# A change to a kernel

A Trainium2 kernel in Tile. Each change is traced through the code before it is run; then its result is given, and at the end why.

## The inputs

From the reference program:

~~~python
D_MODEL = 1024
BATCH = 1
SEQ = 512
DEPTH = 1
MIX_WIDTH = D_MODEL
GLA_HEADS = 4
GLA_DV = MIX_WIDTH // 2 // GLA_HEADS
GLA_DK = GLA_DV // 2
GLA_GATE_RANK = 16
GLA_GATE_NORM = 16.0
GLA_CHUNK = 64
SWA_HEAD_DIM = 64
SWA_Q_HEADS = MIX_WIDTH // 2 // SWA_HEAD_DIM
SWA_KV_HEADS = 2
SWA_BLOCK = 128
SWA_WINDOW = 128
REL_BUCKETS = 32
REL_MAX_DIST = 128
D_FF = 4 * D_MODEL
NORM_EPS = 1e-6
COL_SIZES = (
    GLA_HEADS * GLA_DK,
    GLA_HEADS * GLA_DK,
    GLA_HEADS * GLA_DV,
    GLA_HEADS * GLA_DV,
    2 * GLA_GATE_RANK,
    SWA_Q_HEADS * SWA_HEAD_DIM,
    SWA_KV_HEADS * SWA_HEAD_DIM,
    SWA_KV_HEADS * SWA_HEAD_DIM,
)
IN_COLS = int(sum(COL_SIZES))
SPLITS = [int(s) for s in np.cumsum(COL_SIZES)[:-1]]
DEPTH_2 = 2
HEAD_DIM = 64
Q_HEADS = 8
KV_HEADS = 2
GROUP = Q_HEADS // KV_HEADS
ATTN_WIDTH = Q_HEADS * HEAD_DIM
KV_WIDTH = KV_HEADS * HEAD_DIM
WINDOW = 128
BLOCK = 128
POOL_WIDTH = D_MODEL - ATTN_WIDTH
POOL_WINDOWS = (2, 4, 8, 16)
CONV_K = 31
def setup_inputs(seed=0):
    out = dict(first_inputs(seed))
    for name, value in second_inputs(seed + 1).items():
        if name != "x":
            out[name + "_2"] = value
    return out
def setup_inputs(seed=0):
    import zlib
    import numpy as np
    out = dict(_drawn_inputs(seed))
    spreads = {}
    factors = {'gla_norm': 2.888,
     'swa_sink': 64.0,
     'norm_mix_post': 2.937,
     'norm_mlp_pre': 10.244,
     'norm_mlp_post': 13.203,
     'a_sinks_2': 24.874,
     'c_dw_b_2': 15.511,
     'c_ln_b_2': 48.02,
     'pre_norm_2': 2.671,
     'post_norm_2': 11.351,
     'b_pool_scale_2': 3.141,
     'c_ln_g_2': 18.327}
    for name, (base, spread) in spreads.items():
        noise = np.random.default_rng([zlib.crc32(name.encode()), seed]).standard_normal(out[name].shape)
        drawn = base * np.exp(spread * noise) if base else spread * noise
        out[name] = __import__('jax').numpy.asarray(drawn.astype(out[name].dtype))
    for name, factor in factors.items():
        out[name] = (out[name] * factor).astype(out[name].dtype)
    return out
~~~

## The kernel

This version passes the check below. Parts that the changes do not touch are left out, as marked.

~~~python
from contextlib import ExitStack, contextmanager, nullcontext
import concourse.bass as bass
import concourse.tile as tile
from concourse import mybir
from concourse._compat import with_exitstack
F32 = mybir.dt.float32
F32R = mybir.dt.float32r
U32 = mybir.dt.uint32
AF = mybir.ActivationFunctionType
ALU = mybir.AluOpType
AX = mybir.AxisListType
PSUM = bass.MemoryType.PSUM
DRAM = bass.MemoryType.DRAM
T = 512
D = 1024
EPS = 1e-6
PARTS = ((0, 256), (256, 256))
PE_BLOCK, N_PE = 7, 16
LN_STEPS = 2
EARLY = 4
FULL, HA, HB = (0, 512), (0, 256), (256, 256)
CONV_AFTER = {0: ((0, *FULL, 31),), 1: ((1, *FULL, 0),), 2: ((2, *FULL, 6),), 3: ((3, *FULL, 0),), 4: ((4, *FULL, 31),), 5: ((5, *FULL, 0),), 6: (), 7: ()}
CONV_A = ((6, *HA, 31), (7, *HA, 0))
CONV_B = ((6, *HB, 31), (7, *HB, 0))
DONE = (0,1,2,3,4,5,6,7)
LO = [(0, 0)] * 12
POOL_LO = (1, 3)
LO_MLP = [(0, 0), (1, 1)]
LO_EVEN = [(1, 1), (1, 1)]
TP, PR = 14, 3
PRIO = 1000
PRIO2 = 2500
PRIO0 = 1000
C_IDENT, C_MF, C_MB, C_EDGE, C_SCAN = 0, 128, 256, 384, 448
C_CONST = 960
C_ALIBI = 2048
PSUM_BANKS = {"acc": 2, "s": 2, "tp": 2, "o": 1, "m": 1}
class Net:
    def __init__(self, ctx, tc):
        self.tc, self.nc = tc, tc.nc
        p = lambda name, bufs, **kw: ctx.enter_context(tc.tile_pool(name=name, bufs=bufs, **kw))
        self.const = p("const", 1)
        self.big = p("big", 13)
        self.wp = p("wp", 3)
        self.whp = p("whp", 4)
        self.tp = p("tp", TP)
        self.sqp = p("sqp", 2)
        self.prp = p("prp", PR)
        self.small = p("small", 4)
        self.dram = p("dram", 1, space=DRAM)
        self.psp = {t: p("ps_" + t, n, space=PSUM) for t, n in PSUM_BANKS.items()}
    def b8(self, dt=F32, name="b8"):
        return self.big.tile([128, 4, T], dt, tag="b8", name=name)
    def t2(self, shape=(128, T), dt=F32, name="t2"):
        return self.tp.tile(list(shape), dt, tag="t2", name=name)
    def ps(self, tag, shape=(128, T), name=None):
        return self.psp[tag].tile(list(shape), F32, tag=tag, name=name or "ps_" + tag)
    def xbuf(self):
        return Act([self.b8(F32R, "xh0"), self.b8(F32R, "xh1")], [self.b8(F32R, "xl0"), self.b8(F32R, "xl1")])
    def warm(self, func, after):
        with self.tc.issue_after(after.ins):
            self.nc.scalar.activation(out=self.idle, in_=self.eps, func=func)
    def split_into(self, hi, lo, src):
        nc = self.nc
        nc.scalar.activation(out=hi, in_=src, func=AF.Copy)
        nc.vector.tensor_tensor(out=lo, in0=src, in1=hi.bitcast(F32), op=ALU.subtract)
    def unit(self, loads, width=256, paired=False, dst=None, lo_eng=None, prio=PRIO):
        nc = self.nc
        ctx = self.tc.high_priority(prio) if prio else nullcontext()
        with ctx:
            n = 1024 // width
            raw = self.wp.tile([128, n, width], F32, tag="w", name="w")
            for d, src in loads(raw):
                nc.sync.dma_start(out=d, in_=src)
            if dst is None:
                dst = [(self.whp.tile([128, n, width], F32R, tag="wh", name="wh"),
                        self.whp.tile([128, n, width], F32R, tag="wl", name="wl"))]
            n //= len(dst)
            for d, (hi, lo) in enumerate(dst):
                rw = raw[:, d * n:(d + 1) * n]
                if paired:
                    split = lambda t, f: [t.rearrange(f, v=2, j=2)[:, :, :, i, :] for i in range(2)]
                    rv = split(rw, "p k (v j d) -> p k v j d")
                    hv, lv = (split(t, "p k (j v d) -> p k v j d") for t in (hi, lo))
                else:
                    rv, hv, lv = [rw], [hi], [lo]
                for r, h, l in zip(rv, hv, lv):
                    nc.scalar.activation(out=h, in_=r, func=AF.Copy)
                    (lo_eng or nc.vector).tensor_tensor(out=l, in0=r, in1=h.bitcast(F32), op=ALU.subtract)
        return [(hi[:, k, :], lo[:, k, :]) for hi, lo in dst for k in range(n)]
    def slab(self, *args, **kw):
        return [u for us in self.slab_steps(*args, **kw) for u in us]
    def slab_steps(self, w, c0, r0=0, width=256, rows="n", cols="n", dst=(None, None), lo=(0, 0), prio=PRIO):
        for kh in range(2):
            a = r0 + kh * 512
            def loads(raw, kh=kh, a=a):
                if rows == f"m{kh}":
                    for kv in range(2):
                        yield raw[kv * 64:(kv + 1) * 64], w[
                            a + kv * 256:a + (kv + 1) * 256, c0:c0 + width
                        ].rearrange("(j d) c -> d j c", d=64)
                elif cols == "p":
                    for kv in range(2):
                        yield raw[:, :, kv * 128:(kv + 1) * 128], w[
                            a:a + 512, c0 + kv * 256:c0 + kv * 256 + 128
                        ].rearrange("(k p) c -> p k c", p=128)
                else:
                    yield raw, w[a:a + 512, c0:c0 + width].rearrange("(k p) c -> p k c", p=128)
            yield self.unit(loads, width, cols == "p", dst[kh], self.nc.gpsimd if lo[kh] else None, prio)
    def fm(self, us, i, x, t0=0, nt=T, width=128, tag="acc"):
        nc = self.nc
        ps = self.ps(tag, [width, nt])
        n = 0
        for k, (hi, lo) in enumerate(us):
            xh, xl = x.hi(k, t0, nt), x.lo(k, t0, nt)
            for a, b in ((hi, xh), (hi, xl), (lo, xh)):
                nc.tensor.matmul(out=ps, lhsT=a[:, i * width:(i + 1) * width], rhs=b, start=n == 0, stop=n == 23)
                n += 1
        return ps
    def tm(self, us, x, tb, width=256):
        nc = self.nc
        ps = self.ps("acc", [128, width])
        n = 0
        for k, (hi, lo) in enumerate(us):
            xh, xl = x.hi(k, tb * 128, 128), x.lo(k, tb * 128, 128)
            for a, b in ((xh, hi), (xh, lo), (xl, hi)):
                nc.tensor.matmul(out=ps, lhsT=a, rhs=b, start=n == 0, stop=n == 23)
                n += 1
        return ps
class Act:
    def __init__(self, h, l):
        self.h, self.l = h, l
    def hi(self, k, t0=0, nt=T):
        return self.h[k // 4][:, k % 4, t0:t0 + nt]
    def lo(self, k, t0=0, nt=T):
        return self.l[k // 4][:, k % 4, t0:t0 + nt]
class InOrder:
    def __init__(self, tc):
        self.tc, self.last = tc, {}
    @contextmanager
    def __call__(self):
        traced = self.tc.nc.cur_bb.bb.instructions
        n = len(traced)
        yield
        for ins in traced[n:]:
            if ins.engine not in (mybir.EngineType.DVE, mybir.EngineType.Activation):
                continue
            if ins.engine in self.last:
                self.tc.add_manual_dep(ins, self.last[ins.engine], mybir.DependencyInfo(
                    mybir.DependencyClass.NoSync, mybir.DependencyReason.DATA), reason="issue order")
            self.last[ins.engine] = ins.name
class Norm:
    def __init__(self, net, eng=None, tag="sq"):
        self.net, self.acc, self.seen = net, net.t2(name="nacc"), set()
        self.eng, self.tag = eng or net.nc.vector, tag
    def add(self, src, t0, nt):
        net, nc = self.net, self.net.nc
        acc = self.acc[:, t0:t0 + nt]
        first = [p for p in PARTS if t0 <= p[0] < t0 + nt and p not in self.seen]
        self.seen.update(first)
        if first:
            nc.scalar.activation(out=acc, in_=src, func=AF.Square)
        else:
            sq = net.sqp.tile([128, nt], F32, tag=self.tag, name="sq")
            nc.scalar.activation(out=sq, in_=src, func=AF.Square)
            self.eng.tensor_tensor(out=acc, in0=acc, in1=sq, op=ALU.add)
    def finish(self, t0, nt):
        st = colsum(self.net, [self.acc[:, t0:t0 + nt]], nt)
        return spread(self.net, rsqrt_cols(self.net, st, nt // 128, 1.0 / D), nt)
def colsum(net, srcs, nt, tag="m"):
    nc = net.nc
    n = nt // 128
    st = net.ps(tag, [128, n], name="st")
    for i in range(n):
        for j, src in enumerate(srcs):
            nc.tensor.matmul(out=st[:, i:i + 1], lhsT=src[:, i * 128:(i + 1) * 128], rhs=net.ones[:, 0:1],
                             start=j == 0, stop=j == len(srcs) - 1)
    return st
def rsqrt_cols(net, src, n, scale, tag="r"):
    nc = net.nc
    r = net.small.tile([128, n], F32, tag=f"{tag}{n}", name="r")
    for i, (d, s) in enumerate([(r[:, i:i + 1], s) for i, s in enumerate(src)] if isinstance(src, list) else [(r, src)]):
        net.last_root = nc.scalar.activation(out=d, in_=s, func=AF.Sqrt, scale=scale, bias=net.eps[:, 0:1])
    nc.vector.reciprocal(out=r, in_=r)
    return r
def spread(net, r, nt, tag="tp"):
    nc = net.nc
    rb = net.ps(tag, [128, nt], name="rb")
    for i in range(nt // 128):
        net.last = nc.tensor.matmul(out=rb[:, i * 128:(i + 1) * 128], lhsT=r[:, i:i + 1].to_broadcast([128, 128]),
                         rhs=net.ident, start=True, stop=True)
    return rb
def attention(net, q, kt, v, bias, sink, nsink, span, done):
    nc = net.nc
    def scores(n, kv):
        kb0, kb1 = max(0, n - 1), min(3, n + 1) if span == 3 else n
        off = (kb0 - (n - 1)) * 128
        w = (kb1 - kb0 + 1) * 128
        r = slice(kv * 64, kv * 64 + 64)
        nm, den, es = (net.small.tile([128, 4], F32, tag=t, name=t) for t in ("nm", "den", "es"))
        ls = []
        for j in range(4):
            s = net.ps("s", [128, w])
            nc.tensor.matmul(out=s, lhsT=q[r, j, n * 128:(n + 1) * 128], rhs=kt[r, kb0 * 128:kb0 * 128 + w],
                             start=True, stop=True)
            l = net.t2([128, w], name="l")
            hd = kv * 4 + j
            nc.vector.tensor_tensor_reduce(out=l, in0=s, in1=bias[kv][:, j, off:off + w], scale=-1.0,
                                           scalar=nsink[:, hd:hd + 1], op0=ALU.add, op1=ALU.min,
                                           accum_out=nm[:, j:j + 1])
            nc.scalar.activation(out=l, in_=l, func=AF.Exp, scale=-1.0, bias=nm[:, j:j + 1],
                                 accum_out=den[:, j:j + 1])
            ls.append(l)
        nc.vector.tensor_tensor(out=es, in0=nm, in1=sink[:, kv * 4:kv * 4 + 4], op=ALU.add)
        nc.scalar.activation(out=es, in_=es, func=AF.Exp)
        return ls, den, es, kb0, w
    def sums(n, kv, o, st):
        ls, den, es, kb0, w = st
        r = slice(kv * 64, kv * 64 + 64)
        nc.vector.tensor_tensor(out=den, in0=den, in1=es, op=ALU.add)
        nc.vector.reciprocal(out=den, in_=den)
        for j in range(4):
            nc.vector.tensor_scalar(out=ls[j], in0=ls[j], scalar1=den[:, j:j + 1], scalar2=None, op0=ALU.mult)
        for i in range(w // 128):
            tps = net.ps("tp", [128, 4, 128])
            for j in range(4):
                nc.tensor.transpose(tps[:, j, :], ls[j][:, i * 128:(i + 1) * 128], net.ident)
            pt = net.t2([128, 4, 128], name="pt")
            if i % 2:
                nc.vector.tensor_copy(out=pt, in_=tps)
            else:
                nc.scalar.activation(out=pt, in_=tps, func=AF.Copy)
            nc.tensor.matmul(out=o[r, :], lhsT=v[:, kb0 + i, r], rhs=pt.rearrange("p j q -> p (j q)"),
                             start=i == 0, stop=i == w // 128 - 1)
    units = [(n, kv) for n in range(4) for kv in range(2)]
    st = scores(*units[0])
    yield
    o = None
    for i, (n, kv) in enumerate(units):
        nxt = scores(*units[i + 1]) if i < 7 else None
        yield
        if kv == 0:
            o = net.ps("o")
        sums(n, kv, o, st)
        if kv == 1:
            done(n, o.rearrange("p (j q) -> p j q", j=4))
        yield
        st = nxt
class Side:
    def __init__(self):
        self.q = []
    def add(self, gen):
        self.q.append(gen)
    def step(self, n=1):
        while n > 0 and self.q:
            try:
                next(self.q[0])
                n -= 1
            except StopIteration:
                self.q.pop(0)
    def drain(self):
        self.step(1 << 30)
def weave(main, side, per):
    due = 0.0
    for step in main:
        step()
        due += per
        while due >= 1.0:
            next(side, None)
            due -= 1.0
    for _ in side:
        pass
@with_exitstack
def net_kernel(ctx: ExitStack, tc: tile.TileContext, a, consts, onehot, out):
    nc = tc.nc
    net = Net(ctx, tc)
    const, small = net.const, net.small
    sync, pool = nc.sync, nc.gpsimd
    al = slice(0, 128)
    cs = const.tile([128, C_CONST], F32, name="cs")
    x_t = [net.b8(name="x_t"), net.b8(name="x_t")]
    x_d = a["x"][0]
    xv = [x_t[tb // 2].rearrange("p a t -> p (a t)")[:, (tb % 2) * D:(tb % 2 + 1) * D] for tb in range(4)]
# ... lines 284 to 288 left out
    rows0 = net.t2([8, 128], name="rows0")
    sync.dma_start(out=cs[:, C_IDENT:C_IDENT + 128], in_=consts[:, C_IDENT:C_IDENT + 128])
    sync.dma_start(out=rows0, in_=names[0][1].rearrange("o (k p) -> (o k) p", p=128))
    w_in = a["w_in"][0]
    for tb in range(2):
        sync.dma_start(out=xv[tb], in_=x_d[tb * 128:(tb + 1) * 128, :])
    net.ident = cs[:, C_IDENT:C_IDENT + 128]
    mask_f = cs[:, C_MF:C_MF + 128].bitcast(U32).unsqueeze(1).to_broadcast([128, 4, 128])
    mask_b = cs[:, C_MB:C_MB + 128].bitcast(U32).unsqueeze(1).to_broadcast([128, 4, 128])
    scan_m = cs[:, C_SCAN:C_SCAN + T]
    edge = cs[:, C_EDGE:C_EDGE + 64].rearrange("p (g t) -> p g t", g=4)
    net.ones = const.tile([128, 2], F32, name="ones")
    nc.vector.memset(net.ones, 1.0)
    net.eps = const.tile([128, 1], F32, name="eps")
    nc.vector.memset(net.eps, EPS)
    net.idle = const.tile([128, 1], F32, name="idle")
    vec = const.tile([128, 96], F32, name="vec")
    col = {nm: i * 8 for i, (nm, _) in enumerate(names)}
    g = lambda nm, k: vec[:, col[nm] + k:col[nm] + k + 1]
    pscale = lambda k: vec[:, 80 + k:81 + k]
    gateb = lambda h: vec[:, 84 + h:85 + h]
    vps = net.ps("m", [128, 8], name="vps0")
    nc.tensor.transpose(vps, rows0, net.ident[0:8, 0:8])
    nc.vector.tensor_copy(out=vec[:, 0:8], in_=vps)
    bias_t = const.tile([128, 8 * 384], F32, name="bias_t")
    ss = const.tile([128, 4], F32, name="ss")
    X = net.xbuf()
    first = InOrder(tc)
    def turn(tbs, tags):
        xp = [net.ps(t, [128, 2, 256], name="xT") for t in tags]
        for i, tb in enumerate(tbs):
            for k in range(8):
                nc.tensor.transpose(xp[k // 2][:, k % 2, i * 128:(i + 1) * 128], xv[tb][:, k * 128:(k + 1) * 128],
                                    net.ident)
        return xp
    def halves(xp, j, t0):
        src, ks = xp[j], (2 * j, 2 * j + 1)
        for i, k in enumerate(ks):
            nc.scalar.activation(out=X.hi(k, t0, 256), in_=src[:, i, :], func=AF.Copy, scale=g("norm_mix_pre", k))
        for i, k in enumerate(ks):
            nc.vector.scalar_tensor_tensor(out=X.lo(k, t0, 256), in0=src[:, i, :], scalar=g("norm_mix_pre", k),
                                           in1=X.hi(k, t0, 256).bitcast(F32), op0=ALU.mult, op1=ALU.subtract)
    def squares(tb):
        nc.scalar.activation(out=bias_t[:, (tb % 3) * D:(tb % 3 + 1) * D], in_=xv[tb], func=AF.Square,
                             accum_out=ss[:, tb:tb + 1])
    with first():
        squares(0)
        squares(1)
    us_kv = net.slab(w_in, 2080, prio=0)
    rel = const.tile([33, 8], F32, name="rel")
    nc.vector.memset(rel, -1e30)
    sync.dma_start(out=rel[0:32, :], in_=a["rel_bias"])
    oh = net.t2([33, 512], name="oh")
    sync.dma_start(out=oh, in_=onehot)
    lps = net.ps("acc", [8, 512], name="lps")
    nc.tensor.matmul(out=lps, lhsT=rel, rhs=oh, start=True, stop=True)
    line = net.t2([8, 512], name="line")
    nc.vector.tensor_copy(out=line, in_=lps)
    line_d = net.dram.tile([8, 512], F32, name="line_d")
    pool.dma_start(out=line_d, in_=line)
    bias = [bias_t[:, kv * 1536:(kv + 1) * 1536].rearrange("p (j s) -> p j s", j=4) for kv in range(2)]
    for tb in range(2, 4):
        sync.dma_start(out=xv[tb], in_=x_d[tb * 128:(tb + 1) * 128, :])
    xp = turn((0, 1), ("tp", "tp", "o", "m"))
    for j in range(4):
        halves(xp, j, 0)
    xp = turn((2, 3), ("acc", "acc", "tp", "tp"))
    kv_ps = [net.fm(us_kv, i, X, 0, 256, tag="s") for i in range(2)]
    for j in range(4):
        halves(xp, j, 256)
    kv_ps += [net.fm(us_kv, i, X, 256, 256, tag=t) for i, t in enumerate(("o", "m"))]
    us_q = []
    for step in net.slab_steps(w_in, 1568, cols="p", prio=0):
        us_q += step
    squares(2)
    squares(3)
    ld = line_d[:]
    for kv in range(2):
        pool.dma_start(out=bias[kv], in_=bass.AP(ld.tensor, ld.offset + kv * 2048, [[1, 128], [512, 4], [1, 384]]))
    r0 = const.tile([128, 4], F32, name="r0")
    nc.scalar.activation(out=r0, in_=ss, func=AF.Sqrt, scale=1.0 / D, bias=net.eps[:, 0:1])
    nc.vector.reciprocal(out=r0, in_=r0)
    rbp = spread(net, r0, T)
    rb = net.t2(name="rb0")
    nc.scalar.activation(out=rb, in_=rbp, func=AF.Copy)
    rows = net.t2([88, 128], name="rows")
    for i, (nm, ap) in enumerate(names[1:]):
        pool.dma_start(out=rows[i * 8:(i + 1) * 8, :], in_=ap.rearrange("o (k p) -> (o k) p", p=128))
    pool.dma_start(out=rows[72:76, :], in_=a["b_pool_scale_2"][0:1, :].rearrange("o (k p) -> (o k) p", p=128))
    pool.dma_start(out=rows[76:80, 0:64], in_=a["b_gate_fwd"][0:1, :].rearrange("o (h p) -> (o h) p", p=64))
    pool.dma_start(out=rows[76:80, 64:128], in_=a["b_gate_bwd"][0:1, :].rearrange("o (h p) -> (o h) p", p=64))
    vps = net.ps("tp", [128, 80], name="vps")
    nc.tensor.transpose(vps, rows[0:80, :], net.ident[0:80, 0:80])
    nc.vector.tensor_copy(out=vec[:, 8:88], in_=vps)
    def sinks(ap, nm):
        s = const.tile([128, 8], F32, name=nm)
        pool.dma_start(out=s, in_=ap.to_broadcast([128, 8]))
        ns = const.tile([128, 8], F32, name=nm + "n")
        nc.vector.tensor_scalar(out=ns, in0=s, scalar1=-1.0, scalar2=None, op0=ALU.mult)
        return s, ns
    sink1, nsink1 = sinks(a["swa_sink"][0:1, :], "sk1")
    gnorm = const.tile([128, 128], F32, name="gnorm")
    pool.dma_start(out=gnorm, in_=a["gla_norm"][0:1, :].to_broadcast([128, 128]))
    taps = const.tile([128, 8, 32], F32, name="taps")
    wg = net.t2([32, 4, 128], name="wg")
    pool.memset(wg, 0.0)
    pool.dma_start(out=wg[0:16, :, 0:64], in_=a["w_gate_up_fwd"][0].rearrange("r (h d) -> r h d", h=4))
    last = pool.dma_start(out=wg[16:32, :, 64:128], in_=a["w_gate_up_bwd"][0].rearrange("r (h d) -> r h d", h=4))
    with tc.issue_after(last.ins):
        pool.dma_start(out=cs[:, 128:C_CONST], in_=consts[:, 128:C_CONST])
    def scaled(dst, ps, t0=0, nt=T, scale=None, mul=None):
        m = (mul if mul is not None else rb)[:, t0:t0 + nt]
        if scale is None:
            nc.vector.tensor_tensor(out=dst, in0=ps, in1=m, op=ALU.mult)
        else:
            nc.vector.scalar_tensor_tensor(out=dst, in0=ps, scalar=scale, in1=m, op0=ALU.mult, op1=ALU.mult)
    def v_tok(vt):
        vps = net.ps("tp", [128, 4, 128], name="vps")
        for tb in range(4):
            nc.tensor.transpose(vps[:, tb, :], vt[:, tb * 128:(tb + 1) * 128], net.ident)
        v = net.t2([128, 4, 128], name="vs")
        nc.scalar.activation(out=v, in_=vps, func=AF.Copy)
        return v
    kt, vt = net.t2(name="kt"), net.t2(name="vt")
    for i, ps in enumerate(kv_ps):
        t0 = i // 2 * 256
        scaled((kt, vt)[i % 2][:, t0:t0 + 256], ps, t0, 256)
    q = net.b8(name="q_s")
    back = lambda t: t.rearrange("p (n c) -> p n c", c=128)
    for sl in range(2):
        us = us_q if sl == 0 else net.slab(w_in, 1568 + 128, cols="p")
        for j in range(2):
            ps = net.fm(us, j, X)
            nc.vector.scalar_tensor_tensor(out=back(q[:, sl * 2 + j, :])[:, :, ::-1], in0=back(ps), scalar=0.125,
                                           in1=back(rb), op0=ALU.mult, op1=ALU.mult)
    v = v_tok(vt)
    M = net.xbuf()
    def done1(n, o):
        tt = slice(n * 128, n * 128 + 128)
        o = o[:, :, ::-1]
        nc.scalar.activation(out=M.h[1][:, :, tt], in_=o, func=AF.Copy)
        nc.vector.tensor_tensor(out=M.l[1][:, :, tt], in0=o, in1=M.h[1][:, :, tt].bitcast(F32), op=ALU.subtract)
    q_g, k_g, b_g = net.b8(name="q_g"), net.b8(name="k_g"), net.b8(name="b_g")
    dec = const.tile([128, 4, 8], F32, name="dec")
    def gates():
        with tc.high_priority(PRIO):
            zraw = net.wp.tile([128, 8, 32], F32, tag="w", name="zraw")
            sync.dma_start(out=zraw, in_=w_in[:, 1536:1568].rearrange("(k p) c -> p k c", p=128))
            zh = net.whp.tile([128, 8, 32], F32R, tag="wh", name="zh")
            zl = net.whp.tile([128, 8, 32], F32R, tag="wl", name="zl")
            net.split_into(zh, zl, zraw)
        zu = [(zh[:, k, :], zl[:, k, :]) for k in range(8)]
        z = net.t2([32, T], name="z")
        nc.vector.tensor_tensor(out=z, in0=net.fm(zu, 0, X, width=32), in1=rb[0:32, :], op=ALU.mult)
        es = []
        for h in range(4):
            gp = net.ps(("tp", "tp", "m", "o")[h], name="gp")
            nc.tensor.matmul(out=gp, lhsT=wg[:, h, :], rhs=z, start=True, stop=True)
            e = net.t2(name="e")
            nc.scalar.activation(out=e, in_=gp, func=AF.Abs, bias=gateb(h))
            nc.vector.tensor_scalar(out=b_g[:, h, :], in0=gp, scalar1=gateb(h), scalar2=0.0, op0=ALU.add, op1=ALU.min)
            es.append(e)
        for e in es:
            nc.scalar.activation(out=e, in_=e, func=AF.Exp, scale=-1.0)
        for e in es:
            nc.scalar.activation(out=e, in_=e, func=AF.Ln, bias=1.0)
        for h in range(4):
            b = b_g[:, h, :]
            nc.vector.tensor_tensor(out=es[h], in0=b, in1=es[h], op=ALU.subtract)
            for rr, st_ in ((slice(0, 64), 1), (slice(64, 128), -1)):
                nc.vector.tensor_tensor_scan(out=b[rr, ::st_], data0=scan_m[rr], data1=es[h][rr, ::st_], initial=0.0,
                                             op0=ALU.mult, op1=ALU.add)
    def qk(c0, dst, scale):
        us = []
        def block(j):
            if not us:
                us.extend(net.slab(w_in, c0))
            ps = net.fm(us, j, X)
            t = net.t2(name="qk")
            scaled(t, ps, scale=scale)
            for i in range(2):
                for o in range(2):
                    nc.scalar.activation(out=dst[o * 64:o * 64 + 64, 2 * j + i, :], in_=t[i * 64:i * 64 + 64, :],
                                         func=AF.Copy)
        return [lambda j=j: block(j) for j in range(2)]
    main = [gates] + qk(256, k_g, None) + qk(0, q_g, 0.125)
    weave(main, attention(net, q, kt, v, bias, sink1, nsink1, 3, done1), 3.4)
    va = net.b8(name="va")
    ga = net.b8(name="ga")
    o_g = net.b8(name="o_g")
    oss = const.tile([128, 16], F32, name="oss")
    am = [net.t2([128, 4, 128], name=f"am{d}") for d in range(2)]
    Sh = [net.t2([128, 4, 128], name=f"S{i}") for i in range(2)]
    S = lambda rr, c: Sh[c // 4][rr, c % 4, :]
    for t in am + Sh:
        pool.memset(t, 0.0)
    chunks = lambda t: t.rearrange("p (c t) -> p c t", c=8)
    def gla():
        hs = {}
        def decays(h):
            b = b_g[:, h, :]
            b3 = chunks(b)
            d_ = dec[:, h, :]
            nc.scalar.activation(out=d_[0:64, :], in_=b3[0:64, :, 63], func=AF.Exp, scale=1.0 / 16)
            nc.scalar.activation(out=d_[64:128, :], in_=b3[64:128, :, 0], func=AF.Exp, scale=1.0 / 16)
            ki, qd, ks = net.t2(name="ki"), net.t2(name="qd"), net.t2(name="ks")
            nc.scalar.activation(out=ki, in_=b, func=AF.Exp, scale=-1.0 / 16)
            nc.scalar.activation(out=qd, in_=b, func=AF.Exp, scale=1.0 / 16)
            nc.vector.tensor_tensor(out=ki, in0=ki, in1=k_g[:, h, :], op=ALU.mult)
            nc.vector.tensor_tensor(out=ks.rearrange("p (c t) -> p c t", c=8), in0=chunks(ki),
                                    in1=d_.unsqueeze(2).to_broadcast([128, 8, 64]), op=ALU.mult)
            nc.vector.tensor_tensor(out=qd, in0=qd, in1=q_g[:, h, :], op=ALU.mult)
            kps = net.ps("tp", [128, 4, 128], name="kps")
            for tb in range(4):
                nc.tensor.transpose(kps[:, tb, :], ks[:, tb * 128:(tb + 1) * 128], net.ident)
            kst = net.t2([128, 4, 128], name="kst")
            nc.scalar.activation(out=kst, in_=kps, func=AF.Copy)
            hs[h] = ki, qd, kst
        def states(h):
            ki, qd, kst = hs[h]
            d_ = dec[:, h, :]
            ds = []
            for hf in range(2):
                dp = net.ps("s", [128, 4, 128], name="dp")
                for i in range(4):
                    c = i * 2 + hf
                    rr = slice((c % 2) * 64, (c % 2) * 64 + 64)
                    nc.tensor.matmul(out=dp[:, i, :], lhsT=kst[rr, c // 2, :], rhs=va[rr, c // 2, h * 128:(h + 1) * 128],
                                     start=True, stop=True)
                ds.append(dp)
            for step in range(7):
                for lo_, c, d in ((0, step, 1), (64, 7 - step, -1)):
                    rr = slice(lo_, lo_ + 64)
                    src = ds[c % 2][rr, c // 2, :]
                    if step == 0:
                        nc.scalar.activation(out=S(rr, c + d), in_=src, func=AF.Copy)
                    else:
                        nc.vector.scalar_tensor_tensor(out=S(rr, c + d), in0=S(rr, c), scalar=d_[rr, c:c + 1],
                                                       in1=src, op0=ALU.mult, op1=ALU.add)
            for d, mask in enumerate((mask_f, mask_b)):
                rr = slice(d * 64, d * 64 + 64)
                ap_ = net.ps("tp", [128, 4, 128], name="ap")
                for tb in range(4):
                    tt = slice(tb * 128, tb * 128 + 128)
                    nc.tensor.matmul(out=ap_[:, tb, :], lhsT=ki[rr, tt], rhs=qd[rr, tt], start=True, stop=True)
                nc.vector.copy_predicated(out=am[d], mask=mask, data=ap_)
        def outs(h):
            ki, qd, kst = hs.pop(h)
            vh = lambda tb: va[:, tb, h * 128:(h + 1) * 128]
            op_ = net.ps("o", [128, 4, 128], name="op")
            for tb in range(4):
                nc.tensor.matmul(out=op_[:, tb, :], lhsT=am[0][:, tb, :], rhs=vh(tb), start=True, stop=False)
                nc.tensor.matmul(out=op_[:, tb, :], lhsT=am[1][:, tb, :], rhs=vh(tb), start=False, stop=False)
                for i in range(2):
                    c = tb * 2 + i
                    nc.tensor.matmul(out=op_[i * 64:i * 64 + 64, tb, :], lhsT=qd[:, c * 64:c * 64 + 64], rhs=S(al, c),
                                     start=False, stop=True)
            sq = net.t2([128, 4, 128], name="sqo")
            nc.scalar.activation(out=sq, in_=op_, func=AF.Square)
            nc.scalar.activation(out=o_g[:, h, :], in_=op_.rearrange("p a b -> p (a b)"), func=AF.Copy)
            nc.vector.tensor_reduce(out=oss[:, h * 4:h * 4 + 4], in_=sq, axis=AX.X, op=ALU.add)
        decays(0)
# ... lines 551 to 559 left out
    def tok(c0, dst, eng):
        us = []
        def block(tb):
            if not us:
                us.extend(net.slab(w_in, c0))
            ps = net.tm(us, X, tb)
            nc.scalar.activation(out=dst(tb), in_=ps, func=AF.Copy, scale=r0[:, tb:tb + 1])
        return [lambda tb=tb: block(tb) for tb in range(4)]
    cols = lambda t, i: lambda tb: t[:, tb, i * 256:(i + 1) * 256]
    gla_side = gla()
    for step in tok(512, cols(va, 0), 0):
        step()
    weave(tok(768, cols(va, 1), 0) + tok(1024, cols(ga, 0), 0) + tok(1280, cols(ga, 1), 0), gla_side, 1.1)
    for tb in range(4):
        gt = ga[:, tb, :]
        nc.scalar.activation(out=gt, in_=gt, func=AF.Silu)
        gv = gt.rearrange("p (h d) -> p h d", h=4)
        pool.tensor_tensor(out=gv, in0=gv, in1=gnorm.unsqueeze(1).to_broadcast([128, 4, 128]), op=ALU.mult)
    ro = rsqrt_cols(net, oss, 16, 1.0 / 128)
    for h in range(4):
        tp = net.ps("tp", name="otp")
        for tb in range(4):
            ov = o_g[:, h, tb * 128:(tb + 1) * 128]
            nc.vector.scalar_tensor_tensor(out=ov, in0=ov, scalar=ro[:, h * 4 + tb:h * 4 + tb + 1],
                                           in1=ga[:, tb, h * 128:(h + 1) * 128], op0=ALU.mult, op1=ALU.mult)
            nc.tensor.transpose(tp[:, tb * 128:(tb + 1) * 128], ov, net.ident)
        net.split_into(M.hi(h), M.lo(h), tp)
    H = [net.b8(name="h"), net.b8(name="h")]
    class Post:
        def __init__(self, gpost, gpre, scaled=False, folded=True):
            self.gpost, self.gpre, self.scaled, self.folded = gpost, gpre, scaled, folded
            self.order = InOrder(tc)
            self.y = [net.b8(name="y"), net.b8(name="y")]
            self.norm = self.X = self.rb = None
        def yb(self, k, t0, nt):
            return self.y[k // 4][:, k % 4, t0:t0 + nt]
        def sq(self, src, t0, nt):
            if self.norm is None:
                self.norm = Norm(net)
            self.norm.add(src, t0, nt)
        def take(self, k, ps, t0, nt):
            nc.scalar.activation(out=self.yb(k, t0, nt), in_=ps, func=AF.Copy, scale=g(self.gpost, k))
            self.sq(ps, t0, nt)
        def finish(self, t0, nt):
            if self.X is None:
                self.X = net.xbuf()
                if not self.scaled:
                    self.rb = net.t2(name="rbs")
            X, order = self.X, self.order
            pair = lambda t, j: t[j // 2][:, (j % 2) * 2:(j % 2) * 2 + 2, t0:t0 + nt]
            acc = net.t2([128, 2, nt], name="nacc2")
            rb = self.norm.finish(t0, nt)
            def scale_y(j):
                if self.folded:
                    nc.vector.tensor_tensor(out=pair(self.y, j), in0=pair(self.y, j),
                                            in1=rb.unsqueeze(1).to_broadcast([128, 2, nt]), op=ALU.mult)
                    return
                for k in (j * 2, j * 2 + 1):
                    y = self.yb(k, t0, nt)
                    nc.vector.scalar_tensor_tensor(out=y, in0=y, scalar=g(self.gpost, k), in1=rb, op0=ALU.mult,
                                                   op1=ALU.mult)
            def add_h(j, eng):
                eng.tensor_tensor(out=pair(H, j), in0=pair(self.y, j), in1=pair(H, j), op=ALU.add)
            def hi(j):
                for k in (j * 2, j * 2 + 1):
                    nc.scalar.activation(out=X.hi(k, t0, nt), in_=H[k // 4][:, k % 4, t0:t0 + nt], func=AF.Copy,
                                         scale=g(self.gpre, k))
            def lo(j):
                for k in (j * 2, j * 2 + 1):
                    nc.vector.scalar_tensor_tensor(out=X.lo(k, t0, nt), in0=H[k // 4][:, k % 4, t0:t0 + nt],
                                                   scalar=g(self.gpre, k), in1=X.hi(k, t0, nt).bitcast(F32),
                                                   op0=ALU.mult, op1=ALU.subtract)
            sqs = []
            sts = [net.ps(t, [128, 1], name="st") for t in ("s", "s")] if self.scaled else None
            def square(j):
                d = acc if not sqs else net.prp.tile([128, 2, nt], F32, tag="pr", name="sn")
                nc.scalar.activation(out=d, in_=pair(H, j), func=AF.Square)
                sqs.append(d)
            def gather(i):
                nc.vector.tensor_tensor(out=acc, in0=acc, in1=sqs[i], op=ALU.add)
            for j in (0, 2):
                with order():
                    scale_y(j + 1)
                    add_h(j + 1, pool)
                    scale_y(j)
                    add_h(j, nc.vector)
                    if not self.scaled:
                        hi(j)
                        hi(j + 1)
                    if j == 2 or self.scaled:
                        square(j)
                        square(j + 1)
                    if self.scaled:
                        for sq in sqs[-2:]:
                            for i in range(2):
# ... lines 655 to 696 left out
        us = {}
# ... lines 698 to 710 left out
    A, B = PARTS
    LATE = [(k, None) for k in range(4)] + [(k, p) for p in PARTS for k in range(4, 8)]
    BOTH = [(k, p) for h in range(2) for p in PARTS for k in range(h * 4, h * 4 + 4)]
    def blocks(slab_of, order, x, sink, split, per=3):
        us = {}
        def get(s):
            if s not in us:
                us[s] = slab_of(s)
            return us[s]
        for t0, nt in PARTS if split else ():
# ... lines 721 to 726 left out
    def residual():
        for k in range(8):
            xk = net.t2([128, 4, 128], name="xk")
            sync.dma_start(out=xk, in_=x_d[:, k * 128:(k + 1) * 128].rearrange("(b p) c -> p b c", p=128))
            ps = net.ps("s", name="xT2")
            for tb in range(4):
                nc.tensor.transpose(ps[:, tb * 128:(tb + 1) * 128], xk[:, tb, :], net.ident)
            nc.scalar.activation(out=H[k // 4][:, k % 4, :], in_=ps, func=AF.Copy)
            yield
# ... lines 736 to 739 left out
    X, rb = post.X, post.rb
    w_up, w_down = a["w_up"][0], a["w_down"][0]
    post = Post("norm_mlp_post", "pre0", folded=False)
    for gi in range(4):
        F = net.xbuf()
        def relu2(k, ps, t0, nt):
            v_ = net.t2([128, nt], name="v_")
            nc.vector.scalar_tensor_tensor(out=v_, in0=ps, scalar=0.0, in1=rb[:, t0:t0 + nt], op0=ALU.max, op1=ALU.mult)
            nc.scalar.activation(out=F.hi(k, t0, nt), in_=v_, func=AF.Square)
            pool.tensor_tensor(out=v_, in0=v_, in1=v_, op=ALU.mult)
            nc.vector.tensor_tensor(out=F.lo(k, t0, nt), in0=v_, in1=F.hi(k, t0, nt).bitcast(F32), op=ALU.subtract)
# ... lines 751 to 764 left out
            def take(k, ps, t0, nt):
                y = post.yb(k, t0, nt)
                nc.vector.tensor_tensor(out=y, in0=y, in1=ps, op=ALU.add)
                post.sq(y, t0, nt)
            post.take = take
            out_gemm(lambda s: net.slab(w_down, s * 256, r0=gi * 1024), F, post, LATE)
    X, rb = post.X, post.rb
# ... lines 772 to 780 left out
        tps = net.ps("tp", [128, 4, 32], name="tps")
# ... lines 782 to 786 left out
    kt, vt = net.t2(name="kt"), net.t2(name="vt")
    def put_a(tag, ps, t0, nt):
        if tag[0] == "g":
            sg = sga[:, tag[1], t0:t0 + nt]
            scaled(sg, ps, t0, nt)
            nc.scalar.activation(out=sg, in_=sg, func=AF.Silu)
        elif tag[0] == "q":
            scaled(q[:, tag[1], t0:t0 + nt], ps, t0, nt, scale=0.125)
        else:
            scaled({"k": kt, "v": vt}[tag[0]][:, t0:t0 + nt], ps, t0, nt)
    def slab_a(s):
        return net.slab(wa, (768, 896, 512, 0, 128)[s], cols="n" if s == 2 else "p", lo=LO_EVEN[s] if s < 2 else (0, 0))
# ... lines 799 to 803 left out
    M = net.xbuf()
    def done2(n, o):
        tt = slice(n * 128, n * 128 + 128)
        y = net.t2([128, 4, 128], name="ya")
        nc.vector.tensor_tensor(out=y, in0=o, in1=sga[:, :, tt], op=ALU.mult)
        nc.scalar.activation(out=M.h[0][:, :, tt], in_=y, func=AF.Copy)
        nc.vector.tensor_tensor(out=M.l[0][:, :, tt], in0=y, in1=M.h[0][:, :, tt].bitcast(F32), op=ALU.subtract)
# ... lines 811 to 825 left out
    def gb_block(us, gq):
        if not us:
            us.extend(net.slab(wa, 1792 + (gq // 2) * 256))
        scaled(sgb[:, gq, :], net.fm(us, gq % 2, X))
    main = []
# ... lines 831 to 837 left out
        last = nc.scalar.activation(out=sg, in_=sg, func=AF.Silu)
# ... lines 839 to 850 left out
    X = post.X
    wc = a["c_w_in_2"][0]
    mean_w = const.tile([128, 128], F32, name="mean_w")
    nc.vector.memset(mean_w, 1.0 / D)
    mhalf = const.tile([128, 2], F32, name="mhalf")
# ... lines 856 to 859 left out
    def tap_range(k, t0, nt):
        lo_of = lambda s: max(s - t0, 0)
        src = lambda s: blk(gl, k)[:, t0 + lo_of(s) - s:t0 + nt - s]
        return lambda s: taps[:, k, 30 - s:31 - s], lo_of, src
    def conv_pe(k):
        _, z, src = tap_range(k, 0, T)
        cp = net.ps("o", name="cp")
        for s in range(N_PE):
            nc.tensor.matmul(out=cp[:, z(s):T], lhsT=diag[:, s], rhs=src(s), start=s == 0, stop=s == N_PE - 1)
        return cp
    queue = {}
    def note(key, ins):
        queue.setdefault(key, []).append(ins.ins)
        return ins
    def behind(*keys):
        st = ExitStack()
        for key in keys:
            for ins in queue.get(key, [])[-2:]:
                st.enter_context(tc.issue_after(ins))
        return st
    def conv(k, t0, nt, n_pool, cp=None):
# ... lines 881 to 883 left out
        for s in range(n_dve, 31):
# ... lines 885 to 892 left out
            pr = net.prp.tile([128, nt], F32, tag="pr", name="pr")
# ... lines 894 to 897 left out
        def add(s, out):
            return nc.vector.scalar_tensor_tensor(out=out, in0=src(s), scalar=tap(s), in1=cp[:, z(s):nt], op0=ALU.mult,
                                           op1=ALU.add)
# ... lines 901 to 917 left out
    def glu(usa, usb, i, k, parts):
        for t0, nt in parts:
            dst = blk(gl, k)[:, t0:t0 + nt]
            pb = net.fm(usb, i, X, t0, nt)
            pa = net.fm(usa, i, X, t0, nt)
            with tc.high_priority(PRIO):
                nc.scalar.activation(out=dst, in_=pb, func=AF.Sigmoid)
                nc.vector.tensor_tensor(out=dst, in0=pa, in1=dst, op=ALU.mult)
            side.step(5)
# ... lines 927 to 943 left out
        us = net.slab(wc, 2048 + s * 256, lo=LO[8 + s], prio=PRIO2)
# ... lines 945 to 949 left out
    wl = a["c_w_out_2"][0]
# ... lines 951 to 953 left out
    def wide(hf, u):
        if not hf:
            dst = None
        elif u < 2:
            dst = [(w8[:, u * 2 + d:u * 2 + d + 1], w2()) for d in range(2)]
        else:
            dst = [(w2(), w2()) for d in range(2)]
        ws[hf] += net.unit(lambda raw: [(raw, wl[u * 256:u * 256 + 256, hf * T:hf * T + T].rearrange(
            "(k p) c -> p k c", p=128))], T, dst=dst, prio=0)
# ... lines 963 to 968 left out
    Y = net.xbuf()
    def layer_norm(t0, nt):
        tt = slice(t0, t0 + nt)
# ... lines 972 to 978 left out
        for j in range(4):
# ... lines 980 to 982 left out
            sq = net.sqp.tile([128, 2, nt], F32, tag="sq", name="sn")
# ... lines 984 to 989 left out
        r = small.tile([128, nt // 128], F32, tag="rln", name="rln")
# ... lines 991 to 1006 left out
    ssq = const.tile([128, 4, 2], F32, name="ssq")
    def products(ps, tb, hf, k):
        xh, xl = Y.hi(k, tb * 128, 128), Y.lo(k, tb * 128, 128)
        hi, lo = ws[hf][k]
        for n, (a_, b_) in enumerate(((xh, hi), (xh, lo), (xl, hi))):
            nc.tensor.matmul(out=ps, lhsT=a_, rhs=b_, start=k == 0 and n == 0, stop=k == 7 and n == 2)
    def evict(ps, tb, hf):
        nc.vector.tensor_tensor(out=zt(tb)[:, hf * T:(hf + 1) * T], in0=ps, in1=gpost[:, hf * T:(hf + 1) * T], op=ALU.mult)
        sq = net.sqp.tile([128, T], F32, tag="sq", name="sq")
        nc.scalar.activation(out=sq, in_=ps, func=AF.Square, accum_out=ssq[:, tb, hf:hf + 1])
    def residual_out(tb):
        st = small.tile([128, 1], F32, tag="st1", name="st1")
        nc.vector.tensor_tensor(out=st, in0=ssq[:, tb, 0:1], in1=ssq[:, tb, 1:2], op=ALU.add)
        r = rsqrt_cols(net, st, 1, 1.0 / D)
        for hf in range(2):
            hT = net.ps("s", name="hT")
            for k in range(4):
                nc.tensor.transpose(hT[:, k * 128:(k + 1) * 128], H[hf][:, k, tb * 128:(tb + 1) * 128], net.ident)
            zv = zt(tb)[:, hf * T:(hf + 1) * T]
            nc.vector.scalar_tensor_tensor(out=zv, in0=zv, scalar=r[:, 0:1], in1=hT, op0=ALU.mult, op1=ALU.add)
            sync.dma_start(out=out[0, tb * 128:(tb + 1) * 128, hf * T:(hf + 1) * T], in_=zv)
# ... lines 1028 to 1053 left out
            ps = net.ps("acc", name="acc8")
# ... lines 1055 to 1058 left out
_INS = [
# ... lines 1060 to 1070 left out
    same = (p[:, None] // 64) == (p[None, :] // 64)
# ... lines 1072 to 1093 left out
def kernel(**inputs):
# ... lines 1095 to 1101 left out
    def put(name, arr):
        arr = _np.ascontiguousarray(arr)
        arrays[f"in_{name}_dram"] = arr
        return nc.dram_tensor(f"in_{name}_dram", arr.shape, _mybir.dt.from_np(arr.dtype), kind="ExternalInput").ap()
# ... lines 1106 to 1108 left out
    consts, onehot = put("shape_constants", c), put("shape_onehot", oh)
    out = nc.dram_tensor("out_0_dram", (1, T, D), _mybir.dt.float32, kind="ExternalOutput").ap()
# ... lines 1111 to 1115 left out
~~~

## The check

Each version is built for the chip and then run in the instruction-level simulator with its race detector on. The run must end, and the outputs must be finite and agree with the reference within bounds. A version can fail by a data race, a semaphore race, a deadlock, NaN or inf, wrong values, a read of memory that it has not written, or a refusal by the build. The simulator fills memory that was never written with NaN and refuses most reads of bytes that still belong to an earlier tile. Tile gives a tile its slot at its first write; tiles of one tag take their slots in the order in which the code first writes them, while other ready work may be reordered; a deadlock over slots is found when the kernel is built.

## Change 1, to the kernel above

~~~diff
--- before.py
+++ after.py
@@ -29,6 +29,7 @@
 LO_EVEN = [(1, 1), (1, 1)]
 TP, PR = 14, 3
 PRIO = 1000
+WV1 = 4.2
 PRIO2 = 2500
 PRIO0 = 1000
 C_IDENT, C_MF, C_MB, C_EDGE, C_SCAN = 0, 128, 256, 384, 448
@@ -357,6 +358,24 @@
     for j in range(4):
         halves(xp, j, 256)
     kv_ps += [net.fm(us_kv, i, X, 256, 256, tag=t) for i, t in enumerate(("o", "m"))]
+    wg = net.t2([32, 4, 128], name="wg")
+    rowg = net.t2([8, 128], name="rowg")
+    pool.memset(wg, 0.0)
+    pool.dma_start(out=rowg[0:4, :], in_=a["b_pool_scale_2"][0:1, :].rearrange("o (k p) -> (o k) p", p=128))
+    for i, nm in enumerate(("fwd", "bwd")):
+        pool.dma_start(out=rowg[4:8, i * 64:i * 64 + 64], in_=a["b_gate_" + nm][0:1, :].rearrange("o (h p) -> (o h) p", p=64))
+        pool.dma_start(out=wg[i * 16:i * 16 + 16, :, i * 64:i * 64 + 64],
+                       in_=a["w_gate_up_" + nm][0].rearrange("r (h d) -> r h d", h=4))
+    pool.dma_start(out=cs[:, 128:C_CONST], in_=consts[:, 128:C_CONST])
+    vps = net.ps("acc", [128, 8], name="vpsg")
+    nc.tensor.transpose(vps, rowg, net.ident[0:8, 0:8])
+    nc.vector.tensor_copy(out=vec[:, 80:88], in_=vps)
+    with nullcontext():
+        zraw = net.wp.tile([128, 8, 32], F32, tag="w", name="zraw")
+        sync.dma_start(out=zraw, in_=w_in[:, 1536:1568].rearrange("(k p) c -> p k c", p=128))
+        zh = net.whp.tile([128, 8, 32], F32R, tag="wh", name="zh")
+        zl = net.whp.tile([128, 8, 32], F32R, tag="wl", name="zl")
+        net.split_into(zh, zl, zraw)
     us_q = []
     for step in net.slab_steps(w_in, 1568, cols="p", prio=0):
         us_q += step
@@ -371,15 +390,12 @@
     rbp = spread(net, r0, T)
     rb = net.t2(name="rb0")
     nc.scalar.activation(out=rb, in_=rbp, func=AF.Copy)
-    rows = net.t2([88, 128], name="rows")
+    rows = net.t2([72, 128], name="rows")
     for i, (nm, ap) in enumerate(names[1:]):
         pool.dma_start(out=rows[i * 8:(i + 1) * 8, :], in_=ap.rearrange("o (k p) -> (o k) p", p=128))
-    pool.dma_start(out=rows[72:76, :], in_=a["b_pool_scale_2"][0:1, :].rearrange("o (k p) -> (o k) p", p=128))
-    pool.dma_start(out=rows[76:80, 0:64], in_=a["b_gate_fwd"][0:1, :].rearrange("o (h p) -> (o h) p", p=64))
-    pool.dma_start(out=rows[76:80, 64:128], in_=a["b_gate_bwd"][0:1, :].rearrange("o (h p) -> (o h) p", p=64))
-    vps = net.ps("tp", [128, 80], name="vps")
-    nc.tensor.transpose(vps, rows[0:80, :], net.ident[0:80, 0:80])
-    nc.vector.tensor_copy(out=vec[:, 8:88], in_=vps)
+    vps = net.ps("tp", [128, 72], name="vps")
+    nc.tensor.transpose(vps, rows, net.ident[0:72, 0:72])
+    nc.vector.tensor_copy(out=vec[:, 8:80], in_=vps)
     def sinks(ap, nm):
         s = const.tile([128, 8], F32, name=nm)
         pool.dma_start(out=s, in_=ap.to_broadcast([128, 8]))
@@ -390,12 +406,6 @@
     gnorm = const.tile([128, 128], F32, name="gnorm")
     pool.dma_start(out=gnorm, in_=a["gla_norm"][0:1, :].to_broadcast([128, 128]))
     taps = const.tile([128, 8, 32], F32, name="taps")
-    wg = net.t2([32, 4, 128], name="wg")
-    pool.memset(wg, 0.0)
-    pool.dma_start(out=wg[0:16, :, 0:64], in_=a["w_gate_up_fwd"][0].rearrange("r (h d) -> r h d", h=4))
-    last = pool.dma_start(out=wg[16:32, :, 64:128], in_=a["w_gate_up_bwd"][0].rearrange("r (h d) -> r h d", h=4))
-    with tc.issue_after(last.ins):
-        pool.dma_start(out=cs[:, 128:C_CONST], in_=consts[:, 128:C_CONST])
     def scaled(dst, ps, t0=0, nt=T, scale=None, mul=None):
         m = (mul if mul is not None else rb)[:, t0:t0 + nt]
         if scale is None:
@@ -409,34 +419,9 @@
         v = net.t2([128, 4, 128], name="vs")
         nc.scalar.activation(out=v, in_=vps, func=AF.Copy)
         return v
-    kt, vt = net.t2(name="kt"), net.t2(name="vt")
-    for i, ps in enumerate(kv_ps):
-        t0 = i // 2 * 256
-        scaled((kt, vt)[i % 2][:, t0:t0 + 256], ps, t0, 256)
-    q = net.b8(name="q_s")
-    back = lambda t: t.rearrange("p (n c) -> p n c", c=128)
-    for sl in range(2):
-        us = us_q if sl == 0 else net.slab(w_in, 1568 + 128, cols="p")
-        for j in range(2):
-            ps = net.fm(us, j, X)
-            nc.vector.scalar_tensor_tensor(out=back(q[:, sl * 2 + j, :])[:, :, ::-1], in0=back(ps), scalar=0.125,
-                                           in1=back(rb), op0=ALU.mult, op1=ALU.mult)
-    v = v_tok(vt)
-    M = net.xbuf()
-    def done1(n, o):
-        tt = slice(n * 128, n * 128 + 128)
-        o = o[:, :, ::-1]
-        nc.scalar.activation(out=M.h[1][:, :, tt], in_=o, func=AF.Copy)
-        nc.vector.tensor_tensor(out=M.l[1][:, :, tt], in0=o, in1=M.h[1][:, :, tt].bitcast(F32), op=ALU.subtract)
     q_g, k_g, b_g = net.b8(name="q_g"), net.b8(name="k_g"), net.b8(name="b_g")
     dec = const.tile([128, 4, 8], F32, name="dec")
     def gates():
-        with tc.high_priority(PRIO):
-            zraw = net.wp.tile([128, 8, 32], F32, tag="w", name="zraw")
-            sync.dma_start(out=zraw, in_=w_in[:, 1536:1568].rearrange("(k p) c -> p k c", p=128))
-            zh = net.whp.tile([128, 8, 32], F32R, tag="wh", name="zh")
-            zl = net.whp.tile([128, 8, 32], F32R, tag="wl", name="zl")
-            net.split_into(zh, zl, zraw)
         zu = [(zh[:, k, :], zl[:, k, :]) for k in range(8)]
         z = net.t2([32, T], name="z")
         nc.vector.tensor_tensor(out=z, in0=net.fm(zu, 0, X, width=32), in1=rb[0:32, :], op=ALU.mult)
@@ -458,6 +443,26 @@
             for rr, st_ in ((slice(0, 64), 1), (slice(64, 128), -1)):
                 nc.vector.tensor_tensor_scan(out=b[rr, ::st_], data0=scan_m[rr], data1=es[h][rr, ::st_], initial=0.0,
                                              op0=ALU.mult, op1=ALU.add)
+    kt, vt = net.t2(name="kt"), net.t2(name="vt")
+    for i, ps in enumerate(kv_ps):
+        t0 = i // 2 * 256
+        scaled((kt, vt)[i % 2][:, t0:t0 + 256], ps, t0, 256)
+    gates()
+    q = net.b8(name="q_s")
+    back = lambda t: t.rearrange("p (n c) -> p n c", c=128)
+    for sl in range(2):
+        us = us_q if sl == 0 else net.slab(w_in, 1568 + 128, cols="p")
+        for j in range(2):
+            ps = net.fm(us, j, X)
+            nc.vector.scalar_tensor_tensor(out=back(q[:, sl * 2 + j, :])[:, :, ::-1], in0=back(ps), scalar=0.125,
+                                           in1=back(rb), op0=ALU.mult, op1=ALU.mult)
+    v = v_tok(vt)
+    M = net.xbuf()
+    def done1(n, o):
+        tt = slice(n * 128, n * 128 + 128)
+        o = o[:, :, ::-1]
+        nc.scalar.activation(out=M.h[1][:, :, tt], in_=o, func=AF.Copy)
+        nc.vector.tensor_tensor(out=M.l[1][:, :, tt], in0=o, in1=M.h[1][:, :, tt].bitcast(F32), op=ALU.subtract)
     def qk(c0, dst, scale):
         us = []
         def block(j):
@@ -471,8 +476,8 @@
                     nc.scalar.activation(out=dst[o * 64:o * 64 + 64, 2 * j + i, :], in_=t[i * 64:i * 64 + 64, :],
                                          func=AF.Copy)
         return [lambda j=j: block(j) for j in range(2)]
-    main = [gates] + qk(256, k_g, None) + qk(0, q_g, 0.125)
-    weave(main, attention(net, q, kt, v, bias, sink1, nsink1, 3, done1), 3.4)
+    main = qk(256, k_g, None) + qk(0, q_g, 0.125)
+    weave(main, attention(net, q, kt, v, bias, sink1, nsink1, 3, done1), WV1)
     va = net.b8(name="va")
     ga = net.b8(name="ga")
     o_g = net.b8(name="o_g")
~~~

### Trace

1. Hunks in order.
 - A constant `WV1 = 4.2` is added.
 - After the second pair of `kv_ps`, these are added: `wg` and `rowg` (tag t2), a Pool memset, five small Pool loads, the load of `cs[:, 128:C_CONST]`, a transpose into PSUM tag "acc" copied to `vec[:, 80:88]`, and the loading and splitting of `zraw` into `zh`/`zl` (tags w, wh, wl).
 - `rows` shrinks from 88 to 72 partitions; its transpose becomes `[128, 72]` and fills `vec[:, 8:80]`.
 - The old `wg` block and `cs` load with its `issue_after` go.
 - The k/v scaling, the `q` slabs, `v_tok` and `done1` move below `gates`; the `zraw` block leaves `gates`.
 - `gates()` is called directly between the k/v scaling and the `q` work.
 - `main` loses `gates`; the weave rate becomes `WV1`.

2. Do the new row indices carry the same values to `vec`? Before, rows 72..75 held the pool scale and rows 76..79 the gate biases, landing in columns 8+72 = 80..83 and 84..87. Now `rowg[0:4]` holds the pool scale and `rowg[4:8]` the biases, and the transpose lands in `vec[:, 80:88]`: columns 80..83 and 84..87. `pscale` reads `80 + k` and `gateb` reads `84 + h`, so both agree.

3. Is every byte of `rowg` written? Rows 0..3 get 512 values as 4×128. Rows 4..7 get columns 0..63 at i=0 from "fwd" and 64..127 at i=1 from "bwd". All 8×128 values are covered before `nc.tensor.transpose(vps, rowg, net.ident[0:8, 0:8])`. The start at partition 4 belongs to a DMA, while the engine reads from partition 0. The output is 8 fp32 columns in one bank.

4. Does `rows` of 72 partitions match the loop over `names[1:]`? The list is left out. The old code put another vector at row 72 after the loop and `pscale` starts at column 80, which gives nine names of eight rows, 0..71. With `net.ident[0:72, 0:72]` and output `[128, 72]`, columns 8..79 are filled. Columns 0..7 come from `rows0`, so no column of 0..87 is lost.

5. `wg`: the memset zeroes all 32 partitions, then i=0 writes `wg[0:16, :, 0:64]` and i=1 writes `wg[16:32, :, 64:128]`. These are the old regions with the same sources. The off-diagonal blocks stay zero. The memset and the loads touch the same tile, so Tile's write-after-write tracking orders them, and the gate matmul follows all three by read-after-write. The Pool memset is on SBUF, which is legal.

6. Does losing `issue_after(last.ins)` remove a needed order? That edge only placed the `cs` load behind another load on the Pool queue. The load writes columns 128..959, and the sync load wrote 0..127, so the two do not overlap. `scan_m`, first read in the scans in `gates`, is a view of `cs`; the read is traced after the load and so gets a wait on its completion. The Trainium skill's DMA page says that a queue does not order completion, but here the data wait does it.

7. Weight slots, tag wh with 4 and w with 3. The first writes of wh in order are kv0, kv1, zh, q0, q1, then the second q slab's two units. The first four fill the slots. q1 needs kv0 freed; its last readers are the four `fm` calls into `kv_ps`, all traced before. The second slab's unit 0 takes kv1's slot, and unit 1 takes zh's, freed by `net.fm(zu, 0, X, width=32)`.
 Can that `fm` depend on the second slab? It needs zh, zl, X and an "acc" bank only. The slab has priority 1000, but it merely waits for the slot, so no cycle forms. For w: kv0, kv1, zraw, then q0 and q1 reuse slots whose splits are complete.

8. PSUM "acc" has two banks. In order: `lps`, the two `xT` tiles, the new `vpsg`, the z product, then the q products. The `xT` tiles are read by `halves(xp, j, 256)`, traced before `vpsg`. `vpsg` is released by its copy to `vec`. The z product is released by the multiply with `rb`.

9. Do the gates' banks collide with held `kv_ps`? `kv_ps` holds two "s", one "o" and one "m" until `scaled`. The four gate products use "tp", "tp", "m", "o". The scaling loop now precedes `gates()`, so "m" and "o" are released by readers traced earlier; those readers need only `rb`, which comes from `rbp` in "tp". `rbp` is freed by the copy to `rb`, and the `rows` transpose in "tp" by its copy. Had `gates()` been placed above the scaling, "m" would be held by a later reader; the printed order puts `scaled` first.

10. t2 slots, 14. At `gates` the live tiles are `wg`, `rb`, `kt`, `vt`, `z` and four `e`: 9, plus at most transient `rows`, `rowg`, `line`. In attention two units hold 8 `l`, plus `pt` up to 2, `kt`, `v`, `rb` and one `qk`: 13. Here `wg`, `z` and the `e` tiles no longer share this span, so pressure falls.

11. b8 slots, 13. First-write order becomes x_t two, X four, `b_g`, `q_s`, then `M.h[1]`, `M.l[1]`, `k_g`, `q_g`. That is 12 even with x_t counted. `M.h[0]` and `M.l[0]` are first written after the recurrence. va, ga and o_g then have the thirteenth slot and the two x_t slots. The move of `b_g` ahead of `q_s` adds no tile.

12. Names read at `gates()`: `rb`, `zh`, `zl`, `wg`, `X`, `scan_m`, `b_g`, `gateb` are all bound above the call. `dec` is allocated above too. `q`, `v`, `kt`, `M` and `done1` are bound before the weave. `nullcontext` is imported. The old `last` has no printed reader before it is rebound later.

13. Weave: 4 steps × 4.2 gives 16 side steps of 17 yields. The first step makes 4 advances, the second 4 (due 8.4), the third 4 (12.6), and the fourth 4 (16.8). `for _ in side: pass` runs the rest. The attention units read `q`, `kt`, `v` and `bias`, none of which comes from `qk`, so the rate breaks no data dependence between them. `b_g` is complete before `gla` reads it.

14. Engine rules: the new loads are not casts, the PSUM read of `vpsg` is by VectorE, and the split uses ScalarE then VectorE on SBUF. Pool touches SBUF only.

15. No fault emerged. The riskiest new access is the gate products' reuse of "m" and "o" with `zh` held across the q slabs; it is closed by the scaling loop above `gates()` and by the z product preceding the second slab. The forecast is a pass, with residual doubt over slot scheduling under priorities.

Verdict before the run: it passes the check (chance of passing: 88 in 100).

### Result

The version passed the check.

## Why change 1 passed

A near version deadlocked:

~~~text
DeadlockException: Deadlock detected!
Tile gp_429 (needed by I-430, InstMatmult from kernel.py::431) is waiting for a slot of tag 'm' of pool 'ps_m' (bufs=1); all of that tag's slots are held by ps_m_293.
Tile gp_434 (needed by I-435, InstMatmult from kernel.py::431) is waiting for a slot of tag 'o' of pool 'ps_o' (bufs=1); all of that tag's slots are held by ps_o_268.
Tile ps_acc_888 (needed by I-889, InstMatmult from kernel.py::118) is waiting for a slot of tag 'acc' of pool 'ps_acc' (bufs=2); all of that tag's slots are held by ps_acc_611, ps_acc_740.
[cut]
~~~

From that version to this one:

~~~diff
--- before.py
+++ after.py
@@ -444,9 +444,9 @@
                 nc.vector.tensor_tensor_scan(out=b[rr, ::st_], data0=scan_m[rr], data1=es[h][rr, ::st_], initial=0.0,
                                              op0=ALU.mult, op1=ALU.add)
-    gates()
     kt, vt = net.t2(name="kt"), net.t2(name="vt")
     for i, ps in enumerate(kv_ps):
         t0 = i // 2 * 256
         scaled((kt, vt)[i % 2][:, t0:t0 + 256], ps, t0, 256)
+    gates()
     q = net.b8(name="q_s")
     back = lambda t: t.rearrange("p (n c) -> p n c", c=128)
~~~

The weakest place is PSUM pools "m" and "o", one bank each. `kv_ps` keeps its second pair there, and `gates()` asks for the same banks through `("tp", "tp", "m", "o")[h]`. What keeps it right is that the loop `scaled((kt, vt)[i % 2][:, t0:t0 + 256], ps, t0, 256)` is traced before `gates()`, so those banks are read and released first.

The near version differs only in where `gates()` stands. Its message names the waits: `gp_429` for "m", held by `ps_m_293`, and `gp_434` for "o", held by `ps_o_268`, likely the second `kv_ps` pair.

Why their readers could not simply run early is likely the t2 tag. Tiles of one tag are first written in code order (the check's stated rule), so `kt` and `vt` come behind all four `e` tiles. The third and fourth `e` come from the gate products still waiting for "m" and "o", which closes the cycle. The message is cut and does not print this link; its "acc" line is likely a consequence.

In the kernel before the change, `gates` ran inside the weave, after the scaling. The build found this deadlock, so nothing reached a chip.

The trace in hindsight. Step 9 decided it: it placed `scaled` before `gates()` and named the opposite order as the danger, for "m"; the message shows "o" too.

False steps:
- Step 9, "those readers need only `rb`": they also need t2 slots for `kt` and `vt`, likely what locks the near version.
- Step 10, "and one `qk`: 13": 8 + 2 + `kt`, `v`, `rb`, `qk` is 14, exactly `TP`.
- Step 11, "`M.h[1]`, `M.l[1]`, `k_g`, `q_g`": the first main step writes `k_g` before any side step; `done1` first runs at the fifth advance, so `k_g` precedes M. The total of 12 stands.

Step 4 inferred nine names from a left-out list. The pass settles that and step 15's doubt over slots.

To carry over. When a block is moved ahead of others, check that every single-bank PSUM tile it asks for has its readers traced earlier, and that those readers' own output tiles do not queue in a shared tag behind the moved block's tiles.
